# A change to a kernel

A Trainium2 kernel in raw Bass. Each change is traced through the code before it is run; then its result is given, and at the end why.

## The inputs

From the reference program:

~~~python
D_MODEL = 1024
BATCH = 1
SEQ = 256
DEPTH = 1
HEAD_DIM = 64
RWKV_HEADS = 6
RWKV_W = RWKV_HEADS * HEAD_DIM
D_DECAY_LORA = 64
D_AAA_LORA = 64
D_GATE_LORA = 128
RWKV_SPLITS = (RWKV_W, RWKV_W, RWKV_W, D_DECAY_LORA, D_AAA_LORA, D_GATE_LORA)
RWKV_COLS = sum(RWKV_SPLITS)
GN_EPS = 64e-5
NSA_Q_HEADS = 6
NSA_KV_GROUPS = 2
NSA_Q_PER_KV = NSA_Q_HEADS // NSA_KV_GROUPS
NSA_W = NSA_Q_HEADS * HEAD_DIM
NSA_KV_W = NSA_KV_GROUPS * HEAD_DIM
NSA_N_BRANCH = 3
NSA_SPLITS = (NSA_W,) + (NSA_KV_W,) * 6 + (NSA_Q_HEADS * NSA_N_BRANCH,)
NSA_COLS = sum(NSA_SPLITS)
CMP_LEN = 32
CMP_STRIDE = 16
CMP_HIDDEN = 128
SEL_LEN = 64
SEL_TOPK = 16
WINDOW = 512
Q_BLOCK = 64
FORCED_BONUS = 1e3
NEG_INF = -1e30
S5_GROUPS = 16
S5_CH = 16
S5_W = S5_GROUPS * S5_CH
S5_STATE = 64
DT_MIN = 0.001
DT_MAX = 0.1
D_MIX = RWKV_W + NSA_W + S5_W
N_IN = RWKV_COLS + NSA_COLS + S5_W
D_FF = 2816
CONV_W = 3
PLE_DIM = 256
NORM_EPS = 1e-6
DEPTH_2 = 2
N_POOL_LAYERS = DEPTH_2 // 2
ATTN_BLOCK = 128
def setup_inputs(seed=0):
    out = dict(first_inputs(seed))
    for name, value in second_inputs(seed + 1).items():
        if name != "x":
            out[name + "_2"] = value
    return out
def setup_inputs(seed=0):
    import zlib
    import numpy as np
    out = dict(_drawn_inputs(seed))
    spreads = {}
    factors = {'post_mix_norm': 3.738,
     'pre_ffn_norm': 3.498,
     'post_ffn_norm': 4.765,
     'rw_k_k': 7.73,
     'rw_k_a': 4.228,
     'rw_gn_w': 4.828,
     'rw_gn_b': 4.522,
     'cmp_pe_k': 64.0,
     'cmp_pe_v': 8.0,
     's5_lam_re': 64.0,
     's5_lam_im': 25.6,
     's5_log_dt': 26.544,
     's5_b_re': 36.896,
     's5_b_im': 35.752,
     's5_c_re': 36.808,
     's5_c_im': 36.28,
     'conv_b': 3.578,
     'ple_norm': 8.0,
     'ada_b_2': 3.27,
     'norm1_g_2': 7.089,
     'norm2_g_2': 4.892,
     'pool_scale_2': 3.654,
     'kv_norm_g_2': 8.0,
     'kv_ada_b_2': 8.0,
     'ffn_conv_b_2': 8.0}
    for name, (base, spread) in spreads.items():
        noise = np.random.default_rng([zlib.crc32(name.encode()), seed]).standard_normal(out[name].shape)
        drawn = base * np.exp(spread * noise) if base else spread * noise
        out[name] = __import__('jax').numpy.asarray(drawn.astype(out[name].dtype))
    for name, factor in factors.items():
        out[name] = (out[name] * factor).astype(out[name].dtype)
    return out
~~~

## The kernel

This version passes the check below. Parts that the changes do not touch are left out, as marked.

~~~python
import math
from contextlib import ExitStack
import concourse.bass as bass
from concourse import mybir
F32 = mybir.dt.float32
F32R = mybir.dt.float32r
ALU = mybir.AluOpType
ACT = mybir.ActivationFunctionType
AX = mybir.AxisListType
P = 128
T = 256
D = 1024
KT = D // P
FF = 2816
FT = FF // P
HD = 64
BANKS = 8
# ... lines 18 to 41 left out
class Ledger:
    def __init__(self, eng, own):
        self.eng, self.own, self.count, self.open = eng, own, {}, {}
    def emit(self, ins, signal=None, value=None):
        signal = signal or self.own
        ins.then_inc(signal, 1)
        self.count[signal.name] = value or self.count.get(signal.name, 0) + 1
        self.open[signal.name] = (signal, self.count[signal.name])
    def settle(self):
        for signal, value in self.open.values():
            self.eng.wait_ge(signal, value)
        self.open = {}
def two_block_kernel(nc, a, out):
    ctx = ExitStack()
    with ctx:
        sems = {}
        def sem(name):
            if name not in sems:
                sems[name] = ctx.enter_context(nc.semaphore(name))
            return sems[name]
# ... lines 62 to 85 left out
        par = sb("par", 6 * P + 8)
# ... lines 87 to 107 left out
        arena = place("arena", ARENA0, F32, 1, ARENA)[:, 0, :]
# ... lines 109 to 113 left out
        def parts(name, off, *dims):
            assert off + math.prod(dims) <= ARENA
            return place(name, ARENA0 + off, F32R, *dims)
        banks = ctx.enter_context(nc.psum_tensor("banks", [P, BANKS, 512], F32))
# ... lines 118 to 170 left out
        ring_hi = parts("ring_hi", HI0, HI_SLOTS, SLOT)
        act = at(0, FT, T)
        act_lo, act_hi = parts("act_lo", 0, FT, T), parts("act_hi", 13312, FT, T)
        early_hi = parts("early_hi", M0 + 6144, 2, SLOT)
        eT_lo = parts("eT_lo", 8192, KT, T)
        assert 13312 + FT * T <= HI0
        ct = at(5632, 2, 2, T)
# ... lines 178 to 187 left out
        hn2_lo, hn2_hi = parts("hn2_lo", 14400, KT, T), parts("hn2_hi", 16448, KT, T)
# ... lines 189 to 229 left out
        def col(name, i=0):
            return par[:, row0[name] + i:row0[name] + i + 1]
        def cols(name, n, i=0):
            return par[:, row0[name] + i:row0[name] + i + n]
# ... lines 234 to 248 left out
        for i, (c0, c1) in enumerate(((KC_COL, KC_COL + HD), (VC_COL, VC_COL + HD), (KS_COL, KS_COL + HD),
# ... lines 250 to 259 left out
        for f, nm in enumerate(("cmp_w1_k", "cmp_w1_v")):
            chunk_src["cmp", f] = [a[nm][0].rearrange("(k p) n -> p k n", p=P)]
# ... lines 262 to 264 left out
        for nm, w, n in (("out", w_out, 4), ("pin", a["pool_w_in_2"][0], 4), ("pout", a["pool_w_out_2"][0], 4),
                         ("pleg", a["w_ple_gate"][0], 4), ("kv", a["w_kv_2"], 24), ("dq", a["attn_w_q_2"][0], 12),
                         ("do", a["attn_w_o_2"][0], 4)):
            for i in range(n):
                chunk_src[nm, i] = k256(w, i)
                split.add((nm, i))
        ffn_up = [a["w_up"][0], a["ffn_w_up_2"][0], a["ffn_w_up_2"][1]]
        ffn_down = [a["w_down"][0], a["ffn_w_down_2"][0], a["ffn_w_down_2"][1]]
        for f in range(3):
            for i in range(11):
                for x, nm in enumerate(("ug", "uu")):
                    chunk_src[nm, f, i] = k256(ffn_up[f], 11 * x + i)
                    split.add((nm, f, i))
            for m in range(4):
                for i in range(3):
                    chunk_src["down", f, m, i] = k256(ffn_down[f], m, 8 * i, min(8 * i + 8, FT))
                    split.add(("down", f, m, i))
        chunk_no, split_no = {}, {}
        chunk_landed, chunk_used = {}, {}
        used_at = {}
        def chunk_flat(key):
            n = sum(src.shape[1] * src.shape[2] for src in chunk_src[key])
            s = chunk_no[key] % SLOTS
            if key in early:
                return ring[:, s, 0:n], ring_lo[:, s, 0:n], early_hi[:, early.index(key) % 2, 0:n]
            return (ring[:, s, 0:n], ring_lo[:, s, 0:n],
                    ring_hi[:, split_no[key] % HI_SLOTS, 0:n] if key in split_no else None)
        def chunk_view(key):
            flat = chunk_flat(key)[0]
            if len(chunk_src[key]) > 1:
                n = chunk_src[key][0].shape[2]
                whole = shaped(flat, KT, 256 // n, n)
                return [whole[:, :, i, :] for i in range(256 // n)]
            return [shaped(flat, *chunk_src[key][0].shape[1:])]
        job_no = {}
        psum_ready = sem("psum_ready")
# ... lines 301 to 308 stand in the diff
            while k < n:
                m = min(n - k, P - (r + k) % P)
                pieces.append((r + k, m, src[k:k + m, :]))
                k += m
        soon = [x for x in pieces if x[0] + x[1] <= 3 * P]
        later = [x for x in pieces if x not in soon]
        straddling = [x for x in later if x[0] < 3 * P]
        assert row0["conv_w"] <= 3 * P and not straddling
        soon_total, later_total = 16 * len(soon), 16 * len(later) + 16
        def proj_share(i):
            return (3, 3, 3, 3, 2, 2, 2, 0)[i % 8]
        conv_base = [0, 2 * FT, 3 * FT]
        landed = [sem(f"slot_landed{s}") for s in range(SLOTS)]
        setup_in, small_in = sem("setup_in"), sem("small_in")
        block = ctx.enter_context(nc.Block())
        INV = [("L2", 0, 1, None, 4), ("N2", 1, 0, None, 5), ("L4", 5, 4, None, 6), ("Y1", 4, 7, 7, 8),
               ("T8", 6, 8, 8, 0), ("T8t", 0, None, None, 1), ("Ya", 2, 0, None, 4), ("T16", 1, 4, 0, 5),
               ("T16t", 5, None, None, 6), ("Yb", 3, 5, None, 7), ("T32", 6, 7, 5, 9)]
        def tmat(i):
            return KEEP[3] if i == 9 else TM[i]
        @block.tensor
# ... lines 330 to 339 stand in the diff
                if key not in chunk_no:
                    slot = len(chunk_no) % SLOTS
                    chunk_no[key] = len(chunk_no)
                    landed_count[slot] += 16 * len(chunk_src[key])
                    chunk_landed[key] = (landed[slot], landed_count[slot])
                    if key in early:
                        pe.wait_ge(sem("early_lo"), early.index(key) + 1)
                    elif key in split:
                        split_no[key] = len(split_no)
                        pe.wait_ge(sem("lo_ready"), split_no[key] + 1)
                    else:
                        pe.wait_ge(*chunk_landed[key])
                used_at[key] = job_no[current[0]]
                chunk_used[key] = (psum_ready, used_at[key] + 1)
                if key in split or key in early:
                    k, n = KT if key in early else chunk_src[key][0].shape[1], 0
                    n = chunk_flat(key)[0].shape[1] // k
                    return [shaped(part, k, n) for part in chunk_flat(key)[1:]]
                return chunk_view(key)
            def copied(job):
                pe.wait_ge(*freed(job))
            def mm(o, l, r, start=True, stop=True, **k):
# ... lines 362 to 400 left out
            def first_tiles(rnd, jobs, x, ks=tuple(range(KT))):
                low, high = x
                todo = []
                for job, key, c0 in jobs:
                    b = opened(job)[:, 0:T]
                    todo.append((b, [v[:, :, c0:c0 + P] for v in chunk(key)]))
                for t, (b, (w_lo, w_hi)) in enumerate(todo):
                    for n, k in enumerate(ks):
# ... lines 409 to 412 left out
                for t, (b, (_, w_hi)) in enumerate(todo):
                    for n, k in enumerate(ks):
# ... lines 415 to 425 left out
            def projection(rnd, name, key, x, ms=None, ks=tuple(range(KT))):
                tiles = [((name, m), (key, m // 2), 128 * (m % 2)) for m in range(8)]
                first_tiles(rnd, tiles[:4], x, ks)
                for t in tiles[4:7]:
                    split_tile(*t, x)
                if ms is None:
                    split_tile(*tiles[7], x)
                    return
                b = opened(tiles[7][0])
# ... lines 435 to 438 left out
                w = chunk(tiles[7][1])
# ... lines 440 to 456 left out
            def ada(n=1):
                for _ in range(n):
                    if ada_left:
# ... lines 460 to 470 left out
                        ada_open.append(i)
# ... lines 472 to 479 left out
            turn(("par", 0), [stage[:, i, :] for i in range(3)])
# ... lines 481 to 485 left out
            turn(("par", 1), [stage[:, 3 + i, :] for i in range(3)] + [dt_wide[0:8, :]])
# ... lines 487 to 491 left out
            for x, nm in enumerate(("kc", "kd")):
                for i in range(4):
                    split_tile((nm, i), ("keys", 2 * x + i // 2), 128 * (i % 2), xz)
# ... lines 495 to 586 left out
            def compressed_values():
                for s in range(2):
                    pe.wait_ge(sem("cmp_probs"), s + 1)
                    turn(("ct", s), [csc[:, s, 3 * g:3 * g + 3, :].rearrange("p a b -> p (a b)") for g in range(2)])
                    copied(("ct", s))
# ... lines 592 to 659 left out
            for s in range(2):
                cut = slice(s * P, s * P + P)
                for x, src in enumerate((W[6], W[7], W[8], zs[:, 6:9, :])):
# ... lines 663 to 673 left out
                for k, (name, lw, rw, add, dst) in enumerate(INV):
                    for p in range(2):
# ... lines 676 to 678 left out
                        for c in range(3):
                            o = b[:, c * P:c * P + P]
                            if rw is None:
# ... lines 682 to 749 left out
                copied(("rt", s))
                for q in range(max(1, 4 * s), 4 * s + 4):
                    for c in range(3):
                        o = c * P + 32 * (q % 4)
                        last = mm(b[:, o:o + 32], ST[:, q - 1, c, :], W[9][:, c, 32 * q:32 * q + 32],
                                  start=False, stop=(q == 4 * s + 3), skip_group_check=True)
                close(last)
            for s in range(2):
                copied(("ol", s))
            for c in range(3):
                b = opened(("gm", c))
                close(mm(b[:, 0:T], head_mean[:, :], zs[:, c, :]))
            for c in range(3):
                pe.wait_ge(sem("gn_sq"), c + 1)
                b = opened(("gv", c))
                close(mm(b[:, 0:T], head_mean[:, :], zs[:, 3 + c, :]))
            ada(28)
            ada_columns()
            for i in range(2):
                copied(("glu", i))
            for c in range(3):
                copied(("oT", c))
# ... lines 772 to 778 stand in the diff
                for m in range(4):
                    outs = [opened(("down", f, 2 * m + i)) for i in range(2)]
                    if m == 3:
                        current_job = current[0]
                        b_ms = opened(("ms", ms[0]))
                        current[0] = current_job
                    for c in range(3):
                        if m == 3 and c:
                            mean_square_of(ms[0], b_ms, ms[1], (2 * c - 2, 2 * c - 1))
                        key = ("down", f, m, c)
                        w = chunk(key)
                        n = chunk_src[key][0].shape[1]
                        for i in range(2):
                            for k in range(n):
                                t = 8 * c + k
                                if m == 0 and i == 0:
                                    pe.wait_ge(sem("act_split"), FT * f + t + 1)
                                last = three_passes(outs[i][:, 0:T], [v[:, k, i * P:i * P + P] for v in w],
                                                    (act_lo[:, t, :], act_hi[:, t, :]), t == 0, t == FT - 1)
                            if c == 2:
                                close(last)
                        if c < 2:
# ... lines 801 to 803 left out
                            used_at[key] = job_no["down", f, 2 * m] - 0.5
# ... lines 805 to 908 left out
        def taker(eng):
            def take(job):
                eng.wait_ge(psum_ready, job_no[job] + 1)
                return bank_of(job)
# ... lines 913 to 917 left out
        def small_inputs(eng):
# ... lines 919 to 925 left out
            for ri, nm in enumerate(("s5_b_re", "s5_b_im")):
                eng.dma_start(bfull[:, ri], a[nm][0].rearrange("(j g) n c -> (g n) j c", g=2)).then_inc(small_in, 16)
            for ri, nm in enumerate(("s5_c_re", "s5_c_im")):
                for x in range(2):
                    eng.dma_start(cdup[:, ri, :, HD * x:HD * x + HD],
                                   a[nm][0].rearrange("(f g) c n -> (g c) f n", f=2)).then_inc(small_in, 16)
        @block.sync
        def _(sp):
# ... lines 934 to 939 left out
            for n, key in enumerate(order):
# ... lines 941 to 953 left out
        def _(pool):
# ... lines 955 to 1000 left out
            for hh, sl in enumerate(nsa_slopes(6)):
# ... lines 1002 to 1039 left out
            for j in range(8):
# ... lines 1041 to 1044 left out
                if j >= 2:
                    pool.wait_ge(psum_ready, job_no["y5", j - 2] + 1)
# ... lines 1047 to 1066 left out
        def _(dve):
            led = Ledger(dve, sem("dve_own"))
            v = nc.vector
            take0 = taker(dve)
            ada_jobs = sorted((n, job) for job, n in job_no.items() if job[0] == "adc")
            def modulation_before(job):
                while ada_jobs and ada_jobs[0][0] < job_no[job]:
# ... lines 1074 to 1077 left out
            def take(job):
                modulation_before(job)
                return take0(job)
            def placed(job):
                modulation_before(job)
                dve.wait_ge(*freed(job))
            def tt(o, x, y, op, signal=None, value=None):
                led.emit(v.tensor_tensor(o, x, y, op), signal, value)
            def ts(o, x, s1, op0, s2=None, op1=ALU.bypass, signal=None, value=None):
                led.emit(v.tensor_scalar(o, x, s1, s2, op0, op1) if s2 is not None else
                         v.tensor_scalar(o, x, s1, None, op0), signal, value)
            def stt(o, x, s, y, op0, op1, signal=None, value=None):
                led.emit(v.scalar_tensor_tensor(out=o, in0=x, scalar=s, in1=y, op0=op0, op1=op1), signal, value)
# ... lines 1091 to 1095 left out
            MUL, ADD, SUB = ALU.mult, ALU.add, ALU.subtract
            def low_part(n, low, x, high):
                dve.wait_ge(sem("x_high"), KT + n + 1)
                tt(low, x, high.bitcast(F32), SUB, sem("x_split"))
            led.emit(v.memset(stage[:, :, :], 0.0), sem("stage_clear"))
            led.emit(v.memset(eps_col, EPS), sem("stage_clear"))
            def norm_scale(i):
                placed(("ms", i))
# ... lines 1104 to 1108 left out
            def early_low(c):
                raw, low, high = chunk_flat(early[c])
                dve.wait_ge(sem("early_hi"), c + 1)
                tt(low, raw, high.bitcast(F32), SUB, sem("early_lo"))
            early_low(0)
            norm_scale(0)
            b = take(("par", 0))
            copy(par[:, 0:384], b[:, 0:384], *freed(("par", 0)))
            settle()
            for k in range(KT):
                stt(hn[:, k, :], h[:, k, :], col("pre_mix", k), rs[:, 1, :], MUL, MUL, sem("hn_ready"))
# ... lines 1120 to 1129 left out
            b = take(("par", 1))
            copy(par[:, 384:6 * P + 8], b[:, 0:392], *freed(("par", 1)))
# ... lines 1132 to 1134 left out
            stt(cond[:, :], cond[:, :], 1.0, cols("c", 8), ADD, MUL)
# ... lines 1136 to 1146 left out
            ts(z(4), z(4), MAGIC, SUB)
            settle()
            stt(z(5), z(4), -6.28125, z(3), MUL, ADD)
            settle()
            stt(z(5), z(4), -(2 * math.pi - 6.28125), z(5), MUL, ADD)
# ... lines 1152 to 1156 left out
            stt(z(6), z(5), math.pi / 2, z(6), ADD, ADD)
# ... lines 1158 to 1169 left out
            ts(z(15), z(9), 1.0, SUB)
# ... lines 1171 to 1177 left out
            tt(z(14), z(14), z(17), SUB)
# ... lines 1179 to 1182 left out
            for i in range(RW_TILES):
# ... lines 1184 to 1187 left out
                stt(zs[:, i, 1:T], b[:, 0:T - 1], col("mu", i), zs[:, i, 1:T], MUL, ADD, *freed(("rw", i)))
# ... lines 1189 to 1191 left out
            for ri, (x, y, op) in enumerate(((0, 1, SUB), (1, 0, ADD))):
# ... lines 1193 to 1202 left out
            placed(("gtok",))
# ... lines 1204 to 1231 left out
            def s5_y(j):
                b, q = take(("y5", j)), slice(32 * (j % 4), 32 * (j % 4) + 32)
                f = j // 4
                stt(ygel[q, f, :], uT[q, f, :], par[q, row0["s5_d"] + f:row0["s5_d"] + f + 1], b[q, 0:T], MUL, ADD,
                    *freed(("y5", j)))
            slopes6 = nsa_slopes(6)
            def nsa_bias(i):
# ... lines 1239 to 1241 left out
                if i >= 2:
                    dve.wait_ge(psum_ready, job_no["np", i - 2] + 1)
                stt(nsc[:, u, :, 0:nk], dist[:, s, 0:nk].unsqueeze(1).broadcast_to([P, 2, nk]), -slopes6[hh],
# ... lines 1245 to 1248 left out
            def nsa_out(i):
# ... lines 1250 to 1257 left out
                stt(o, b[:, 0:HD], nst[:, i % 4, 3, 0:1], o, MUL, ADD)
                settle()
                stt(o, b[:, HD:2 * HD], nst[:, i % 4, 3, 1:2], o, MUL, ADD, *freed(("nv", i)))
# ... lines 1261 to 1267 left out
            for j in range(8):
# ... lines 1269 to 1278 left out
                elif j == 3:
# ... lines 1280 to 1288 left out
                    for s in range(2):
                        tt(csc[:, s, :, 0:NCMP], csc[:, s, :, 0:NCMP], cst[:, s, 0, :].unsqueeze(2).broadcast_to([P, 6, NCMP]),
                           SUB, sem("cmp_shifted"))
                    nsa_bias(0)
                elif j == 4:
# ... lines 1294 to 1300 left out
                    for s in range(2):
                        stt(cst[:, s, 3, :], cst[:, s, 2, :], row_ok[:, s:s + 1], gate[:, s, 0::3], MUL, MUL)
# ... lines 1303 to 1306 left out
                    for s in range(2):
                        b = take(("ct", s))
                        if s:
                            dve.wait_ge(psum_ready, job_no["cpv", 0] + 1)
                        copy(cpt[0:96, :, :], shaped(b[0:96, 0:T], 2, P), *freed(("ct", s)))
# ... lines 1312 to 1316 left out
            for i in range(3, 12):
                nsa_round(i)
                if i == 5:
                    for m in range(2):
                        placed(("glu", 2 + m))
# ... lines 1322 to 1326 left out
                elif i == 6:
                    dve.wait_ge(sem("lora_tanh"), 2)
                    ts(zs[:, 10, :], zs[:, 10, :], 0.5, MUL, 0.5, ADD, signal=sem("lora_in"))
                    for c in range(3):
                        placed(("wp", c))
# ... lines 1332 to 1336 left out
                    tt(W[0], W[1], W[0], SUB, sem("logs"))
# ... lines 1338 to 1341 left out
                elif i == 7:
                    for c in range(3):
                        placed(("ap", c))
# ... lines 1345 to 1356 left out
                elif i == 9:
# ... lines 1358 to 1364 left out
                    for c in range(3):
                        stt(W[5][:, c, :], rr[:, c, :], col("r_k", c), kk_[:, c, :], MUL, MUL,
                            sem("bonus_in") if c == 2 else None)
                    tt(W[7], W[4], W[3], MUL)
                    stt(W[6].rearrange("p a b -> p (a b)"), W[4].rearrange("p a b -> p (a b)"), -1.0,
# ... lines 1370 to 1383 left out
            for s in range(2):
# ... lines 1385 to 1400 left out
                for name, _l, _r, add, to in INV:
                    b = take((name, s, 0))
                    if add is None:
# ... lines 1404 to 1415 left out
                for r in range(4):
                    q = 4 * s + r
                    if q < 7:
                        b = three(take(("H", s, r)))
                        for c in range(3):
                            o = ST[:, 0, c, :] if q == 0 else HB[:, r, c, :]
                            stt(o, b[:, c, :], Pend[:, c, q:q + 1], head_ones[:, :], MUL, MUL,
# ... lines 1423 to 1431 left out
                for r in range(4):
                    q = 4 * s + r
                    if 0 < q < 7:
                        b = three(take(("st", q)))
                        for c in range(3):
                            stt(ST[:, q, c, :], b[:, c, :], Pend[:, c, q:q + 1], HB[:, r, c, :], MUL, ADD,
                                *(freed(("st", q)) if c == 2 else (None, None)))
            for s in range(2):
                placed(("ol", s))
            for c in range(3):
                b = take(("gm", c))
                tt(zs[:, c, :], zs[:, c, :], b[:, 0:T], SUB, *freed(("gm", c)))
            for c in range(3):
                b = take(("gv", c))
                ts(zs[:, 6 + c, :], b[:, 0:T], GN_EPS, ADD, signal=freed(("gv", c))[0], value=freed(("gv", c))[1])
                settle()
                rec(zs[:, 6 + c, :], zs[:, 6 + c, :], sem("gn_rec"))
            for c in range(3):
                dve.wait_ge(sem("gn_root"), c + 1)
                stt(zs[:, c, :], zs[:, c, :], col("gn_w", c), zs[:, 6 + c, :], MUL, MUL)
                settle()
                stt(zs[:, c, :], zs[:, c, :], col("gn_b", c), W[11][:, c, :], ADD, ADD)
                settle()
                tt(hn[:, c, :], zs[:, c, :], W[10][:, c, :], MUL, sem("mix_rw"))
            for c in range(3):
                low_part(5 + c, hn_lo[:, c, :], hn[:, c, :], hn_hi[:, c, :])
            def add_normed(i, gain, y):
                norm_scale(i)
                for k in range(KT + 2):
                    settle()
                    if k < KT:
                        stt(y[:, k, :], y[:, k, :], col(gain, k), rs[:, 1, :], MUL, MUL)
                    if k >= 2:
                        tt(h[:, k - 2, :], h[:, k - 2, :], y[:, k - 2, :], ADD, sem("h_ready"))
# ... lines 1466 to 1501 stand in the diff
                        b = take(("down", f, m))
                        stt(h[:, m, :], b[:, 0:T], mc(f - 1, 5, m), h[:, m, :], MUL, ADD, *freed(("down", f, m)))
            def modulated(n, rnd, x, low, high, shift):
                for k in range(KT):
                    stt(x[:, k, :], h[:, k, :], gsc[:, 8 * n + k:8 * n + k + 1], rs[:, 1, :], MUL, MUL, sem("x_scaled"))
                for k in range(KT):
                    dve.wait_ge(sem("x_high"), KT * (rnd + 1) + k + 1)
                    stt(low[:, k, :], x[:, k, :], mod[:, shift + k:shift + k + 1], high[:, k, :].bitcast(F32), ADD, SUB,
                        sem("x_split"))
            add_normed(1, "post_mix", yb)
            norm_scale(2)
            for k in range(KT):
                stt(hn[:, k, :], h[:, k, :], col("pre_ffn", k), rs[:, 1, :], MUL, MUL, sem("hn_ready"))
            for k in range(KT):
                low_part(8 + k, hn_lo[:, k, :], hn[:, k, :], hn_hi[:, k, :])
            for n, (l, sc, gn) in enumerate(((0, 1, cols("norm1", 8)), (0, 4, cols("norm2", 8)), (2, 1, cols("kv_norm", 8)),
                                             (1, 1, cols("norm1", 8, 8)), (1, 4, cols("norm2", 8, 8)))):
                c0 = 48 * l + 8 * sc
                stt(gsc[:, 8 * n:8 * n + 8], mod[:, c0:c0 + 8], 1.0, gn, ADD, MUL, sem("gains"))
            ffn(0)
            dve.wait_ge(sem("late_consts"), 1)
# ... lines 1523 to 1538 left out
            for k in range(KT):
                stt(eb[:, k, :], eb[:, k, :], col("ple_norm", k), rs[:, 1, :], MUL, MUL)
            settle()
            for m in range(8):
                placed(("pg", m))
                stt(yb[:, m, :], yb[:, m, :], 1.0, eb[:, m, :], ADD, MUL)
            settle()
            for m in range(8):
                stt(h[:, m, :], yb[:, m, :], 0.5, h[:, m, :], MUL, ADD, sem("h_ready"))
            norm_scale(5)
            modulated(0, 3, hn, hn_lo, hn_hi, 0)
            for gq in range(4):
                for i in range(2):
                    placed(("pi", 2 * gq + i))
# ... lines 1553 to 1561 left out
                for i in range(2):
                    tt(pu[:, 2 * gq + i, :], src[:, i, :], pu[:, 2 * gq + i, :], SUB, sem("pooled"))
                settle()
            for m in range(8):
                placed(("pp", m))
                low_part(32 + m, eT_lo[:, m, :], eT[:, m, :], hn_hi[:, m, :])
            for m in range(8):
                b = take(("po", m))
                stt(h[:, m, :], b[:, 0:T], mc(0, 2, m), h[:, m, :], MUL, ADD, *freed(("po", m)))
# ... lines 1571 to 1579 left out
            def dil_bias(i):
                hh, s, u = i // 2, i % 2, i % 2
                nk = P * (s + 1)
                if i >= 2:
                    dve.wait_ge(psum_ready, job_no["dp", i - 2, s] + 1)
                for job, brs in (("da", (0, 1)), ("db", (2,))):
                    b = take((job, i))
                    for br in brs:
                        last = br != 0
                        o = T * (br % 2)
                        stt(dsc[:, u, br * nk:br * nk + nk], bdist[:, br, s, 0:nk], -float(slopes48[16 * br + hh]),
# ... lines 1591 to 1594 left out
            def dil_out(i):
                hh, s, u = i // 2, i % 2, i % 2
                if s:
                    b = take(("dp", i, 1))
                    if i >= 2:
                        dve.wait_ge(psum_ready, job_no["dy", i - 2] + 1)
# ... lines 1601 to 1612 left out
            for m in range(8):
                placed(("dt", m // 2))
                low_part(64 + m, hn_lo[:, m, :], hn[:, m, :], hn_hi[:, m, :])
            for m in range(8):
                b = take(("dw", m))
                stt(h[:, m, :], b[:, 0:T], mc(1, 2, m), h[:, m, :], MUL, ADD, *freed(("dw", m)))
# ... lines 1619 to 1624 left out
            for k in range(KT):
                stt(hn[:, k, :], h[:, k, :], col("final", k), rs[:, 1, :], MUL, MUL, sem("hn_ready"))
# ... lines 1627 to 1630 left out
        def _(act_):
            led = Ledger(act_, sem("act_own"))
            take0 = taker(act_)
            sum_jobs = sorted((n, job) for job, n in job_no.items() if job[0] == "ada")
            settle = led.settle
            def af(o, x, func=ACT.Identity, signal=None, value=None, **k):
                led.emit(nc.scalar.activation(o, x, func, **k), signal, value)
            def sums_before(job):
                while sum_jobs and sum_jobs[0][0] < job_no[job]:
                    aj = sum_jobs.pop(0)[1]
                    b = take0(aj)
                    if aj[1] >= 2:
                        act_.wait_ge(psum_ready, job_no["adc", aj[1] - 2] + 1)
                    af(sums[:, aj[1] % 2, :], b, ACT.Identity, *freed(aj))
# ... lines 1645 to 1647 left out
            def reach(job):
                sums_before(job)
                while high_done[0] < len(split_order):
                    n = high_done[0]
                    key = split_order[n]
                    before = [split_order[n - HI_SLOTS]] if n >= HI_SLOTS else []
                    earlier = before + chunk_order[max(0, chunk_no[key] - SLOTS):max(0, chunk_no[key] - SLOTS + 1)]
                    if any(used_at[x] >= job_no[job] for x in earlier) or job_no[job] <= job_no["ol", 1]:
                        break
                    if n == 0:
                        act_.wait_ge(psum_ready, job_no["ol", 1] + 1)
                    for x in before:
                        act_.wait_ge(*chunk_used[x])
                    act_.wait_ge(*chunk_landed[key])
                    raw, _, high = chunk_flat(key)
                    af(high, raw, ACT.Identity, sem("hi_ready"))
                    high_done[0] += 1
            def take(job):
                reach(job)
                return take0(job)
            def gone(job):
                reach(job)
                act_.wait_ge(*freed(job))
            def high_part(x_hi, x, **k):
                af(x_hi, x, ACT.Identity, sem("x_high"), **k)
            act_.wait_ge(sem("stage_clear"), 2)
            stage_rows(act_, soon[1::2], sem("soon_in"))
# ... lines 1675 to 1683 left out
            def root(i):
                b = take(("ms", i))
                af(rs[:, 0, :], b[:, 0:T], ACT.Sqrt, *freed(("ms", i)), bias=eps_col)
            squares(hn, lambda k: act_.wait_ge(*freed(("xT", k // 2))))
            def early_high(c):
                if c >= 2:
                    act_.wait_ge(*chunk_used[early[c - 2]])
                act_.wait_ge(*chunk_landed[early[c]])
                raw, _, high = chunk_flat(early[c])
                af(high, raw, ACT.Identity, sem("early_hi"))
            stage_rows(act_, later[1::2], sem("later_in"))
            act_.dma_start(dt_rows[0:8, :], a["s5_log_dt"].rearrange("l (j g) -> (l j) g", g=2)).then_inc(sem("later_in"), 16)
# ... lines 1696 to 1698 left out
            for k in range(KT):
                act_.wait_ge(sem("hn_ready"), k + 1)
                high_part(hn_hi[:, k, :], hn[:, k, :])
            af(cond[:, :], cols("c", 8), ACT.Tanh, sem("cond_tanh"), scale=0.5)
            act_.wait_ge(*freed(("par", 1)))
            af(s5v[:, 0, :], cols("log_dt", 8), ACT.Exp, sem("s5_dt"))
            act_.wait_ge(sem("s5_lr"), 1)
            af(s5v[:, 2, :], s5v[:, 1, :], ACT.Exp)
            act_.wait_ge(sem("s5_angle"), 1)
            af(s5v[:, 7, :], s5v[:, 5, :], ACT.Sin, sem("theta_ready"))
            af(s5v[:, 8, :], s5v[:, 6, :], ACT.Sin, sem("theta_ready"))
            act_.wait_ge(sem("derived"), 1)
            def rw(i):
                b = take(("rw", i))
                af(zs[:, i, :], b[:, 0:T], ACT.Identity, sem("shift_own"), scale=omm(i))
            def q_(i):
                b = take(("q", i))
                af(qT[:, i, :], b[:, 0:T], ACT.Identity, *freed(("q", i)), scale=0.125)
            def vtok_(s):
                b = take(("vtok", s))
                af(vtok[:, s, :], b[:, 0:T], ACT.Identity, *freed(("vtok", s)))
            def kc_(i):
                b = take(("kc", i))
                af(kcs[0:64, i, :], b[0:64, 0:T])
                af(kcs[64:128, i, 0:T - 1], b[64:128, 1:T], ACT.Identity, *freed(("kc", i)))
            def kd_(i):
                b = take(("kd", i))
                af(kd[:, i, :], b[:, 0:T], ACT.Identity, *freed(("kd", i)))
            def u_(i):
                b = take(("u", i))
                af(uT[:, i, :], b[:, 0:T], ACT.Identity, *freed(("u", i)))
            def gtok_(_):
                b = take(("gtok",))
                af(gate[:, :, :].rearrange("p a b -> p (a b)"), b[:, 0:36], ACT.Tanh, *freed(("gtok",)), scale=0.5)
# ... lines 1733 to 1736 left out
            for c, readers in enumerate(by_chunk):
# ... lines 1738 to 1741 left out
            act_.wait_ge(*freed(("rw", 9)))
            af(zs[0:64, 9, :], zs[0:64, 9, :], ACT.Tanh, sem("lora_tanh"))
            act_.wait_ge(*freed(("rw", 10)))
            af(zs[:, 10, :], zs[:, 10, :], ACT.Tanh, sem("lora_tanh"), scale=0.5)
            b = take(("cmq",))
            act_.wait_ge(sem("tables"), 2)
            for i in range(4):
                q = slice(32 * i, 32 * i + NCMP)
                af(chid[q, :], b[q, 0:P], ACT.Identity, *(freed(("cmq",)) if i == 3 else (None, None)))
            b = shaped(take(("cmph",))[:, 0:P], 4, 32)[:, :, 0:NCMP]
            af(hid[:, 0:2, 0:NCMP], b[:, 0:2, :], ACT.Gelu_apprx_tanh)
            af(hidv[:, :, :, 0:NCMP], b[:, 2:4, :].unsqueeze(2).broadcast_to([P, 2, 3, NCMP]), ACT.Gelu_apprx_tanh,
               *freed(("cmph",)))
            b = take(("kcT",))
            af(kcT[:, :, :], shaped(b[:, 0:30], 2, NCMP), ACT.Identity, *freed(("kcT",)))
            for s in range(2):
                reach(("cs", 1, 1))
                act_.wait_ge(sem("cmp_shifted"), s + 1)
                af(csc[:, s, :, 0:NCMP], csc[:, s, :, 0:NCMP], ACT.Exp, sem("cmp_exp"))
            def nsa_exp(i):
                s, u = i // 6, i % 2
                nk = P * (s + 1)
                reach(("ns", i))
                act_.wait_ge(sem("nsa_max"), i + 1)
                for br in range(2):
                    af(nsc[:, u, br, 0:nk], nsc[:, u, br, 0:nk], ACT.Exp, sem("nsa_probs") if br else None,
                       bias=nst[:, i % 4, 0, br:br + 1], accum_out=nst[:, i % 4, 1, br:br + 1])
            def nsa_copy(i):
                s, u = i // 6, i % 2
                b = take(("np", i))
                if i >= 2:
                    act_.wait_ge(psum_ready, job_no["nv", i - 2] + 1)
                af(npt[:, u].rearrange("p (a b) c -> p a b c", a=2)[:, :, 0:s + 1, :],
                   shaped(b, 2, 2, P)[:, :, 0:s + 1, :], ACT.Identity, *freed(("np", i)))
            nsa_exp(0)
            for i in range(12):
# ... lines 1778 to 1780 left out
                if i == 2:
                    for f in range(2):
                        for j in range(4 * f, 4 * f + 4):
                            reach(("y5", j))
                            act_.wait_ge(*freed(("y5", j)))
                        af(ygel[:, f, :], ygel[:, f, :], ACT.Gelu_apprx_tanh, sem("ygel_ready"))
                elif i == 5:
                    for m in range(2):
                        b = take(("glu", 2 + m))
                        af(s5g[:, m, :], b[:, 0:T], ACT.Tanh, *freed(("glu", 2 + m)), scale=0.5)
                elif i == 6:
                    for c in range(3):
                        b = take(("wp", c))
                        af(W[0][:, c, :], b[:, 0:T], ACT.Tanh, *freed(("wp", c)), scale=0.5, bias=hw0(c))
                elif i == 7:
                    for c in range(3):
                        b = take(("ap", c))
                        af(W[3][:, c, :], b[:, 0:T], ACT.Tanh, *freed(("ap", c)), scale=0.5, bias=ha0(c))
                    for c in range(3):
                        b = take(("gp", c))
                        af(W[10][:, c, :], b[:, 0:T], ACT.Identity, *freed(("gp", c)))
                    reach(("gp", 2))
                    act_.wait_ge(sem("logs"), 1)
                    af(W[2], W[1], ACT.Exp, sem("exps"), scale=-1.0)
                    af(W[0], W[0], ACT.Exp, sem("exps"))
                    af(W[1], W[1], ACT.Exp, sem("exps"))
                elif i == 8:
                    reach(("kks", 2))
                    act_.wait_ge(sem("kk_rec"), 1)
                    af(W[5], W[5], ACT.Sqrt, sem("kk_root"))
            for c in range(3):
                b = take(("oT", c))
                high_part(hn_hi[:, 3 + c, :], b[:, 0:T])
                af(hn[:, 3 + c, :], b[:, 0:T], ACT.Identity, *freed(("oT", c)))
# ... lines 1815 to 1817 left out
            for s in range(2):
                for x in range(4):
                    b = take(("tk", s, x))
                    o = AM[:, :, 0, :] if x == 0 else tok4[:, x]
                    af(o, shaped(b[:, 0:384], 3, P), ACT.Identity, *freed(("tk", s, x)))
                for name, _l, _r, add, dst_ in INV:
                    if add is not None:
                        continue
                    b = take((name, s, 1))
                    af(tmat(dst_)[:, 1], shaped(b[:, 0:384], 3, P), ACT.Identity, *freed((name, s, 1)))
                b = take(("au", s, 1))
                af(AU[:, :, :, HD:P], shaped(b[:, 0:384], 3, 2, HD), ACT.Identity, *freed(("au", s, 1)))
                b = take(("ol", s))
                af(zs[:, 0:3, s * P:s * P + P], shaped(b[:, 0:384], 3, P), ACT.Identity, *freed(("ol", s)))
            for c in range(3):
                reach(("gm", c))
                act_.wait_ge(*freed(("gm", c)))
                af(zs[:, 3 + c, :], zs[:, c, :], ACT.Square, sem("gn_sq"))
            reach(("gv", 2))
            for c in range(3):
                act_.wait_ge(sem("gn_rec"), c + 1)
                af(zs[:, 6 + c, :], zs[:, 6 + c, :], ACT.Sqrt, sem("gn_root"))
            reach(("gv", 2))
            for c in range(3):
                act_.wait_ge(sem("mix_rw"), c + 1)
                high_part(hn_hi[:, c, :], hn[:, c, :])
            def out_squares(jobs, y):
                sqrt_table()
                for k, job in enumerate(jobs):
                    b = take(job)
                    af(sqb[:, k, :], b[:, 0:T], ACT.Square, sem("squares") if k % 2 else None)
                    af(y[:, k, :], b[:, 0:T], ACT.Identity, *freed(job))
            def h_at(n):
                return lambda k: act_.wait_ge(sem("h_ready"), 8 * n + k + 1)
            def modulate(n, high, x, sh):
                for k in range(KT):
                    act_.wait_ge(sem("x_scaled"), 8 * n + k + 1)
                    high_part(high[:, k, :], x[:, k, :], bias=mod[:, sh + k:sh + k + 1])
# ... lines 1856 to 1879 stand in the diff
            root(2)
            for k in range(KT):
                act_.wait_ge(sem("hn_ready"), 8 + k + 1)
                high_part(hn_hi[:, k, :], hn[:, k, :])
            ffn(0)
            out_squares([("down", 0, m) for m in range(8)], yb)
            root(3)
            for k in range(KT):
                act_.wait_ge(sem("h_ready"), 8 + k + 1)
                high_part(hn_hi[:, k, :], h[:, k, :])
            out_squares([("pl", m) for m in range(8)], eb)
            root(4)
            for m in range(8):
                b = take(("pg", m))
                af(yb[:, m, :], b[:, 0:T], ACT.Tanh, *freed(("pg", m)), scale=0.5)
            squares(hn, h_at(2))
            root(5)
            modulate(0, hn_hi, hn, 0)
            for m in range(8):
                b = take(("pi", m))
                af(pu[:, m, :], b[:, 0:T], ACT.Identity, *freed(("pi", m)))
            for m in range(8):
                b = take(("pp", m))
                high_part(hn_hi[:, m, :], b[:, 0:T], scale=col("pool_scale", m))
                af(eT[:, m, :], b[:, 0:T], ACT.Identity, *freed(("pp", m)), scale=col("pool_scale", m))
# ... lines 1905 to 1912 left out
            def projected(c):
                u = c % 2
                for br in range(3):
                    for i in range(2):
                        b = take(("dk", c, br, i))
                        yield af(dk[:, u, 2 * br + i, :], b[:, 0:T], ACT.Identity, *freed(("dk", c, br, i)))
                for br in range(3):
                    for s in range(2):
                        b = take(("dv", c, br, s))
                        yield af(dv[:, u, s, br, :], b[:, 0:T], ACT.Identity, *freed(("dv", c, br, s)))
                for br in range(3):
                    for i in range(2):
                        b = take(("dq", c, br, i))
                        yield af(dq[:, u, 2 * br + i, :], b[:, 0:T], ACT.Identity, *freed(("dq", c, br, i)),
                                 scale=0.125)
            for _ in projected(0):
                pass
            def dil_exp(i):
                s, u = i % 2, i % 2
                n = 3 * P * (s + 1)
                reach(("db", i))
                act_.wait_ge(sem("dil_max"), i + 1)
                af(dsc[:, u, 0:n], dsc[:, u, 0:n], ACT.Exp, sem("dil_probs"), bias=dst[:, i % 4, 0:1],
                   accum_out=dst[:, i % 4, 1:2])
            dil_exp(0)
            for i in range(32):
                b = take(("dp", i, 0))
                if i >= 2:
                    act_.wait_ge(psum_ready, job_no["dy", i - 2] + 1)
                af(dpt[:, i % 2, 0:3, :], shaped(b[:, 0:384], 3, P), ACT.Identity, *freed(("dp", i, 0)))
# ... lines 1943 to 1948 left out
            for j in range(4):
# ... lines 1950 to 1952 left out
                af(hn[:, 2 * j:2 * j + 2, :], shaped(b, 2, T), ACT.Identity, *freed(("dt", j)))
# ... lines 1954 to 1959 left out
            for s in range(2):
                b = take(("fin", 2 * s + 1))
                af(outt[:, s, 512:1024], b, ACT.Identity, *freed(("fin", 2 * s + 1)))
# ... lines 1963 to 1984 left out
~~~

## The check

Each version is built for the chip and then run in the instruction-level simulator with its race detector on. The run must end, and the outputs must be finite and agree with the reference within bounds. A version can fail by a data race, a semaphore race, a deadlock, NaN or inf, wrong values, a read of memory that it has not written, or a refusal by the build. The simulator fills memory that was never written with NaN and refuses most reads of bytes that still belong to an earlier tile.

## Change 1, to the kernel above

~~~diff
--- before.py
+++ after.py
@@ -301,8 +301,15 @@
         bank_free = [sem(f"bank_free{b}") for b in range(BANKS)]
         def bank_of(job):
             return banks[:, job_no[job] % BANKS, :]
+        free_rank = {}
+        def given_back(job):
+            if job[0] == "ug" and job[1] == 0:
+                return sem("act_split"), job[2] + 1
+            if job[0] == "uu" and job[1] > 0:
+                return sem("act_split"), FT * job[1] + job[2] + 1
+            return None
         def freed(job):
-            return bank_free[job_no[job] % BANKS], job_no[job] // BANKS + 1
+            return given_back(job) or (bank_free[job_no[job] % BANKS], free_rank[job])
         pieces = []
         for name, src in vecs:
             r, n, k = row0[name], src.shape[0], 0
@@ -330,10 +337,15 @@
         def _(pe):
             landed_count = [0] * SLOTS
             current = [None]
+            job_list, ranks = [], [0] * BANKS
             def opened(job):
                 n = job_no[job] = len(job_no)
+                job_list.append(job)
                 if n >= BANKS:
-                    pe.wait_ge(bank_free[n % BANKS], n // BANKS)
+                    pe.wait_ge(*freed(job_list[n - BANKS]))
+                if not given_back(job):
+                    ranks[n % BANKS] += 1
+                    free_rank[job] = ranks[n % BANKS]
                 current[0] = job
                 return banks[:, n % BANKS, :]
             def chunk(key):
@@ -772,7 +784,8 @@
             projection(0, "out", "out", (hn_lo, hn_hi), (1, sqb), (3, 4, 5, 6, 7, 0, 1, 2))
             down_used = [0]
             def ffn(f, first, ms):
-                tiles = [((nm, f, j), (nm, f, j // 2), 128 * (j % 2)) for j in range(FT) for nm in ("ug", "uu")]
+                tiles = [((nm, f, 2 * i + x), (nm, f, i), 128 * x) for i in range(FT // 2) for nm in ("ug", "uu")
+                         for x in range(2)]
                 first_tiles(first, tiles[:4], (hn_lo, hn_hi))
                 for t in tiles[4:]:
                     split_tile(*t, (hn_lo, hn_hi))
@@ -1466,36 +1479,43 @@
             def ffn(f):
                 W0, B0, n = (row0["conv_w"], row0["conv_b"], 44) if f == 0 else \
                     (row0["fconv_w"] + 66 * (f - 1), row0["fconv_b"] + 22 * (f - 1), 22)
+                def in_psum(j):
+                    return bank_of(("ug", f, j))[:, T:2 * T] if f == 0 else bank_of(("uu", f, j))[:, 0:T]
                 def product(j):
                     u = j % 2
                     dve.wait_ge(sem("gate_act"), FT * f + j + 1)
-                    other = ct[:, u, 1, :] if f == 0 else take(("uu", f, j))[:, 0:T]
-                    tt(act[:, j, :], other, ct[:, u, 0, :], MUL)
-                    tt(act_hi[:, j, :], other, ct[:, u, 0, :], MUL, *((sem("act_ready"),) if f == 0 else freed(("uu", f, j))))
+                    if f:
+                        take(("uu", f, j))
+                    other, y = ct[:, u, 1 if f == 0 else 0, :], in_psum(j)
+                    tt(act_hi[:, j, :], other, y, MUL)
+                    tt(y, other, y, MUL, sem("act_ready"))
                 def act_low(j):
-                    tt(act_lo[:, j, :], act[:, j, :], act_hi[:, j, :].bitcast(F32), SUB, sem("act_split"))
-                parts = ("ug", "uu") if f == 0 else ("ug",)
-                for j in range(FT):
-                    bs = []
-                    for x, nm in enumerate(parts):
-                        bs.append(take((nm, f, j)))
-                        dve.wait_ge(sem("conv_own"), conv_base[f] + len(parts) * j + x + 1)
-                        t = ct[:, j % 2, x, :]
-                        w = W0 + n + 22 * x + j
-                        stt(t[:, 1:T], bs[x][:, 0:T - 1], par[:, w:w + 1], t[:, 1:T], MUL, ADD)
-                    settle()
-                    for x, nm in enumerate(parts):
-                        t = ct[:, j % 2, x, :]
-                        w = W0 + 22 * x + j
-                        stt(t[:, 2:T], bs[x][:, 0:T - 2], par[:, w:w + 1], t[:, 2:T], MUL, ADD, *freed((nm, f, j)))
-                    if j > 1:
-                        act_low(j - 2)
-                    if j:
-                        product(j - 1)
-                settle()
-                act_low(FT - 2)
-                product(FT - 1)
-                settle()
+                    dve.wait_ge(sem("act_ready"), FT * f + j + 1)
+                    tt(act_lo[:, j, :], in_psum(j), act_hi[:, j, :].bitcast(F32), SUB, sem("act_split"))
+                def convolved(x, j, between=None):
+                    nm = ("ug", "uu")[x]
+                    b = take((nm, f, j))
+                    dve.wait_ge(sem("conv_own"), conv_base[f] + (4 * (j // 2) + 2 * x + j % 2 if f == 0 else j) + 1)
+                    t = ct[:, j % 2, x, :]
+                    w = W0 + 22 * x + j
+                    stt(t[:, 1:T], b[:, 0:T - 1], par[:, w + n:w + n + 1], t[:, 1:T], MUL, ADD)
+                    first_tap = led.count["dve_own"]
+                    if between is not None:
+                        act_low(between)
+                    dve.wait_ge(sem("dve_own"), first_tap)
+                    stt(t[:, 2:T], b[:, 0:T - 2], par[:, w:w + 1], t[:, 2:T], MUL, ADD,
+                        *((sem("conv_done"),) if f == 0 and x == 0 else freed((nm, f, j))))
+                for j in range(0, FT, 2):
+                    convolved(0, j, j - 1 if j else None)
+                    convolved(0, j + 1)
+                    if f == 0:
+                        convolved(1, j)
+                    product(j)
+                    if f == 0:
+                        convolved(1, j + 1, j)
+                    else:
+                        act_low(j)
+                    product(j + 1)
                 act_low(FT - 1)
                 if f:
                     for m in range(8):
@@ -1856,24 +1876,31 @@
             def ffn(f):
                 W0, B0, n = (row0["conv_w"], row0["conv_b"], 44) if f == 0 else \
                     (row0["fconv_w"] + 66 * (f - 1), row0["fconv_b"] + 22 * (f - 1), 22)
-                parts = ("ug", "uu") if f == 0 else ("ug",)
-                def own(j):
-                    for x, nm in enumerate(parts):
-                        b = take((nm, f, j))
-                        if j >= 2:
-                            act_.wait_ge(*((sem("act_ready"), j - 1) if f == 0 else freed(("uu", f, j - 2))))
-                        w, bc = W0 + 2 * n + 22 * x + j, B0 + 22 * x + j
-                        af(ct[:, j % 2, x, :], b[:, 0:T], ACT.Identity, sem("conv_own"), scale=par[:, w:w + 1],
-                           bias=par[:, bc:bc + 1])
+                def own(x, j):
+                    b = take((("ug", "uu")[x], f, j))
+                    if j >= 2:
+                        act_.wait_ge(sem("act_ready" if x or f else "gate_act"), FT * f + j - 1)
+                    w, bc = W0 + 2 * n + 22 * x + j, B0 + 22 * x + j
+                    af(ct[:, j % 2, x, :], b[:, 0:T], ACT.Identity, sem("conv_own"), scale=par[:, w:w + 1],
+                       bias=par[:, bc:bc + 1])
                 def gated(j):
-                    act_.wait_ge(*freed(("ug", f, j)))
+                    reach(("uu", f, j))
                     t = ct[:, j % 2, 0, :]
-                    af(t, t, ACT.Gelu_apprx_tanh if f == 0 else ACT.Silu, sem("gate_act"))
-                for j in range(FT):
-                    own(j)
-                    if j:
-                        gated(j - 1)
-                gated(FT - 1)
+                    if f == 0:
+                        act_.wait_ge(sem("conv_done"), j + 1)
+                        af(bank_of(("ug", f, j))[:, T:2 * T], t, ACT.Gelu_apprx_tanh, sem("gate_act"))
+                    else:
+                        act_.wait_ge(*freed(("ug", f, j)))
+                        af(t, t, ACT.Silu, sem("gate_act"))
+                for j in range(0, FT, 2):
+                    own(0, j)
+                    own(0, j + 1)
+                    gated(j)
+                    if f == 0:
+                        own(1, j)
+                    gated(j + 1)
+                    if f == 0:
+                        own(1, j + 1)
             out_squares([("out", m) for m in range(8)], yb)
             root(1)
             squares(hn, h_at(0))
~~~

### Trace

1. The diff, hunk by hunk.
   - Hunk 1: `given_back` and `free_rank` are added. `freed` returns `act_split` for `ug` with f=0 and `uu` with f>0, otherwise `bank_free` with a rank.
   - Hunk 2: `opened` waits on the freeing of job n-8 and hands out ranks per bank.
   - Hunk 3: the PE tile order becomes ug 2i, ug 2i+1, uu 2i, uu 2i+1.
   - Hunk 4 (DVE `ffn`): the products land in a PSUM bank through `in_psum`. Taps are issued by `convolved`. Among the semaphores are `conv_done`, `act_ready`, `act_split` and `gate_act`, and the two `settle()` calls per trip go.
   - Hunk 5 (ACT `ffn`): for f=0 Gelu writes bank columns T to 2T. The waits that guard `ct` change.

2. Ranks. Could `bank_free` counts slip when a given-back job sits between two normal ones? Take bank jobs A (rank r), B = ug(0,j), C. B is opened after `bank_free` reaches r. C is opened after `act_split` reaches j+1 and gets rank r+1. B never increments `bank_free`, because the f=0 `ug` second tap signals `conv_done`. The f>0 `ug` tap and the f=0 `uu` tap use `freed`, whose rank form matches. The counts agree.

3. `act_split` order. For f=0 and j=0, DVE issues `convolved(0,0)`, `convolved(0,1)`, `convolved(1,0)`, `product(0)`, `convolved(1,1,0)` containing `act_low(0)`, then `product(1)`. Trip j=2 begins with `convolved(0,2,1)`, hence `act_low(1)`. The last trip, j=20, gives `act_low(19)` and `act_low(20)`, and `act_low(21)` follows the loop. That is 22 increments in ascending order, so j+1 names the right one. With f=1, 22+j+1 holds too.

4. Does the PE order deadlock with eight banks? Ignoring interleaved jobs, ug(4) reuses ug(0)'s bank and waits for `act_split` 1. `act_low(0)` needs uu(1), opened four jobs earlier. At the end down 0 and 1 wait for ug 18 and 19, and down 4 and 5 for `act_split` 21 and 22. PE's own act waits need those anyway. For f=1, uu(4) waits for 22+1, supplied by `act_low(0)`, which needs only ug 0, ug 1 and uu 0. No cycle appears. `HI_SLOTS` and `SLOTS` are defined in lines left out, but in the tile order each weight chunk's uses are now contiguous.

5. ACT reuse of `ct`. `own(0,2)` at f=0 waits for `gate_act` 1, so Gelu(0) has read slot 0. `own(1,2)` waits for `act_ready` 1, so `product(0)` has read `ct[:, 0, 1]`. For f=1, `own(0,2)` waits for `act_ready` 23, which is `product(0)` of that round. At j=21 the f=0 values are 20, the product or gate of 19. The slots are protected from early overwriting.

6. Legality and bank sharing. Product and `act_low` each have one PSUM input, and PSUM writes are fp32, as the Trainium skill's PSUM page requires. Does ACT's Gelu into ug(j)'s upper half meet DVE in the same bank? `gated(j)` waits for `conv_done` j+1, after both taps have read that bank, and DVE returns to it only after `gate_act` j+1. PE has finished the bank by `psum_ready` and returns after `act_split`. The accesses are ordered.

7. RAW in the taps. The first tap signals `dve_own`. `first_tap` captures its count, and `dve.wait_ge(sem("dve_own"), first_tap)` precedes the second. `act_low(j)` waits for `act_ready` FT*f+j+1 from the last product write. The earlier `act_hi` write is an earlier DVE operation on a strict FIFO queue, so it is finished by then. These two dependences close.

8. What orders the second tap before the product? For f=0, j=0, `convolved(1, 0)` ends with `stt(t[:, 2:T], ..., *freed(("uu",0,0)))`, where t is `ct[:, 0, 1, :]`. The next call, `product(0)`, does `dve.wait_ge(sem("gate_act"), 1)` and then `tt(act_hi[:, 0, :], other, y, MUL)` with other = `ct[:, 0, 1, :]`. The tap's completion signal is a `bank_free` semaphore, and DVE does not wait on it between these two instructions. For f=0 `product` has no `take` either.

9. Could `gate_act` 1 imply that tap indirectly? ACT's order is `own(0,0)`, `own(0,1)`, `gated(0)`, `own(1,0)`, `gated(1)`, `own(1,1)`. `gated(0)` waits for `conv_done` 1, the second tap of x=0. It is issued before ACT writes `ct[:, 0, 1]` through `own(1,0)`, so `gate_act` 1 can be reached before the uu tap starts. It carries nothing about that tap.

10. The odd half: `convolved(1,1,0)` performs `act_low(0)` between its taps, then waits for the first tap, then issues the second. `product(1)` follows and waits for `gate_act` 2, again issued before `own(1,1)`. The middle trip j=10 and the last j=20 have the same sequence, with `gate_act` 11, 12 and 21, 22. All 22 f=0 products read columns 2 to 255 of a tile whose writer was the preceding DVE datapath instruction.

11. Does DVE queue order cover that? The Trainium skill's VectorE page states that the DRAIN does not make a same-engine read-after-write safe, and that the end of a just-written tile was measured stale without a semaphore. In the earlier code `settle()` stood between conv(j-1)'s taps and `product(j-1)`, and another before `product(FT - 1)`. Those waits are the ones removed. Step 7's waits cover other pairs only.

12. For f>0, `other` is the Silu output of `ct[:, u, 0]`. `gated` waits for `freed(("ug", f, j))` and `product` for `gate_act`, so both edges exist. The defect is confined to f=0, which always executes.

13. Weighing. Banks, ranks, slot reuse and PSUM operands hold up in the printed lines. The unordered write and read of `ct[:, u, 1, :]` on DVE occurs in every f=0 product. No schedule creates an edge for it, so the race detector should meet it at the first product, before any value comparison. The forecast is a data race.

Verdict before the run: it fails with a data race (chance of passing: 7 in 100).

### Result

The version failed with a data race.

~~~text
RaceCondition: Single-core race (core 0)
READ(arena) without proper synchronization with prior op WRITE(arena) which is DVE instruction #505, but this READ is only synchronized with DVE instructions through #504.
Prior Instruction I-13632 : DVE TensorScalarPtr wait:S[dve_own]>=202 out=[dt.float32@arena_set+5890:[[27520, 128], [1, 254]]] in=[dt.float32@banks_set+1024:[[4096, 128], [1, 254]], dt.float32@par_set+320:[[776, 128], [1, 1]], dt.float32@arena_set+5890:[[27520, 128], [1, 254]]] op0=AluOpType.mult reverse0=False op1=AluOpType.add reverse1=False apply_transpose=False is_tensor_scalar_addr=False is_scalar_tensor_tensor=True is_tensor_tensor_scan=False negate_second_output=False  update:S[bank_free2]++1
Current Instruction I-13634 : DVE TensorTensor wait:S[gate_act]>=1 out=[dt.float32r@act_hi_set:[[5632, 128], [1, 256]]] in=[dt.float32@arena_set+5888:[[27520, 128], [1, 256]], dt.float32@banks_set+256:[[4096, 128], [1, 256]]] op=AluOpType.mult  update:S[dve_own]++1
  Fi
~~~

## Trying a fix

Step 8 found this fault. I-13632, DVE #505, is the uu second tap writing arena+5890 and signalling `bank_free2`; I-13634 is `product(0)` reading arena+5888 after only `gate_act` 1. Synchronization stops at #504. `product` must wait for `freed(("uu", f, j))` for every f=0 tile.

~~~diff
--- before.py
+++ after.py
@@ -1487,4 +1487,6 @@
                     if f:
                         take(("uu", f, j))
+                    else:
+                        dve.wait_ge(*freed(("uu", f, j)))
                     other, y = ct[:, u, 1 if f == 0 else 0, :], in_psum(j)
                     tt(act_hi[:, j, :], other, y, MUL)
~~~

The wait names exactly the signal of the second uu tap, with the rank that `opened` gave it, and covers even and odd tiles through all 22 products. The tap is issued before the wait and needs nothing later, so no deadlock should follow. No increment or space is added. The remaining risk is a second fault behind the first, in the new bank sharing or in left-out lines that count `act_ready` or weight slots. Chance of passing: 83 in 100.

The patched version passed the check.

The pass confirms that a wait for the uu tap's own signal ends the race in `product`, and that the simulator meets no further fault behind it; the patched version was not run on a chip. The patch cures the fault, and keeps the new tile order, the PSUM products and the bank hand-back.

## Why change 1 failed

A read of a tile that the same engine has just written needs an explicit drain, or a wait on the completion of the writer or of a later compute instruction of the same queue, as in step 7, or on a signal that another engine raised after such a wait; queue order is not enough, by the Trainium skill's VectorE page. Before the change a `settle()` between the taps and the product supplied that wait. On a chip, stale columns of `ct` could enter `act_hi`, which the instruction right behind the tap writes; that harm was not run in this kernel.

The trace in hindsight. The forecast was right. Step 8 decided it by matching the tap's `freed(("uu",0,0))` signal against the lone `gate_act` wait, and step 9 ruled out an indirect edge.

Two statements need correcting, and neither changes the forecast. Step 1 says that "the two `settle()` calls per trip go"; the earlier DVE loop had one `settle()` per trip and two more after the loop, and all three calls are removed. Step 4 says that uu(1) was "opened four jobs earlier"; in the order ug 0, ug 1, uu 0, uu 1, ug 2, ug 3, uu 2, uu 3, ug 4 it is opened five jobs before ug(4), so the dependence still points backwards.

The patched version's pass supports, for the simulator, what the trace says of bank ranks, `act_split` counts, `ct` reuse and the absence of deadlock. Step 4 rested partly on left-out slot counts.

To carry over. When full settles on a Vector queue are replaced by waits on named signals, check for each read of a just-written tile that an explicit drain or a wait covers the completion of its last writer, the wait through the signal of that writer or of a later compute instruction of the same queue; another engine's signal counts only if it follows such a wait.
